# A change to a kernel

A Trainium2 kernel in raw Bass. Each change is traced through the code before it is run; then its result is given, and at the end why.

## The inputs

From the reference program:

~~~python
D_MODEL = 1024
BATCH = 1
SEQ = 512
DEPTH = 1
GRID_W = 64
CTX_LEN = 256
MIX_W = D_MODEL
GDN_W = MIX_W // 2
GDN_DK = 128
GDN_DV = 128
GDN_HEADS = GDN_W // GDN_DV
SSM_W = MIX_W - GDN_W
SSM_HEADDIM = 64
SSM_HEADS = SSM_W // SSM_HEADDIM
SSM_GROUPS = 2
SSM_STATE = 128
SHORT_CONV = 3
CHUNK = 64
D_FF = ((8 * D_MODEL // 3 + 127) // 128) * 128
FFN_CONV = 3
EPS = 1e-6
GDN_SPLITS = (GDN_HEADS * GDN_DK, GDN_HEADS * GDN_DK, GDN_HEADS * GDN_DV, GDN_W, 2 * GDN_HEADS, 2 * GDN_HEADS)
SSM_SPLITS = (SSM_W, SSM_W, SSM_GROUPS * SSM_STATE, SSM_GROUPS * SSM_STATE, 2 * SSM_HEADS)
IN_DIM = sum(GDN_SPLITS) + sum(SSM_SPLITS)
GDN_CONV_CH = 2 * GDN_HEADS * GDN_DK + GDN_HEADS * GDN_DV
SSM_CONV_CH = SSM_W + 2 * SSM_GROUPS * SSM_STATE
DEPTH_2 = 2
Q_BLOCK = 128
N_A = DEPTH_2 // 2
N_B = DEPTH_2 - N_A
ALPHA = (2.0 * DEPTH_2) ** 0.25
BETA = (8.0 * DEPTH_2) ** -0.25
A_HEAD_DIM = 64
A_HEADS = D_MODEL // A_HEAD_DIM
LORA_W = 64
LORA_A = 64
LORA_G = 128
def setup_inputs(seed=0):
    out = dict(first_inputs(seed))
    for name, value in second_inputs(seed + 1).items():
        if name != "x":
            out[name + "_2"] = value
    return out
def setup_inputs(seed=0):
    import zlib
    import numpy as np
    out = dict(_drawn_inputs(seed))
    spreads = {}
    factors = {'ctx': 3.745,
     'c_ctx': 5.155,
     'b_ada': 3.844,
     'norm1_g': 2.746,
     'gdn_norm_g': 6.624,
     'ssm_conv_b': 7.277,
     'ssm_D': 35.432,
     'ssm_norm_g': 4.793,
     'norm2_g': 3.63,
     'ffn_conv_b': 8.0,
     'a_w1_2': 8.0,
     'a_w2_2': 8.0,
     'a_a0_2': 7.003,
     'a_k_k_2': 19.452,
     'a_k_a_2': 5.488,
     'a_lnx_g_2': 5.904,
     'a_lnx_b_2': 8.0,
     'b_subln_g_2': 5.179}
    for name, (base, spread) in spreads.items():
        noise = np.random.default_rng([zlib.crc32(name.encode()), seed]).standard_normal(out[name].shape)
        drawn = base * np.exp(spread * noise) if base else spread * noise
        out[name] = jnp.asarray(drawn.astype(out[name].dtype))
    for name, factor in factors.items():
        out[name] = (out[name] * factor).astype(out[name].dtype)
    return out
~~~

## The kernel

This version passes the check below. Parts that the changes do not touch are left out, as marked.

~~~python
from collections import namedtuple
from contextlib import ExitStack
import numpy as np
import concourse.bass as bass
from concourse import mybir
F32 = mybir.dt.float32
ALU = mybir.AluOpType
ACT = mybir.ActivationFunctionType
AX = mybir.AxisListType
def named(**items):
    return namedtuple("Named", list(items))(**items)
class Program:
# ... lines 13 to 15 left out
P = 128
D = 1024
KD = D // P
SEQ = 512
CTX = 256
TOK = SEQ + CTX
# ... lines 22 to 25 left out
KF = DFF // P
# ... lines 27 to 35 left out
NEG = -1e30
RING = 3
# ... lines 38 to 66 left out
def bucket_onehot():
# ... lines 68 to 71 left out
    b = np.where(rel > 0, 16, 0) + np.where(n < 8, n, np.minimum(large, 15))
# ... lines 73 to 85 stand in the diff
    order += [(w, i) for w in ("w_r", "w_k") for i in range(2)] + [("lora", 0)] + [("w_v", i) for i in range(2)]
    order += [("w_o", i) for i in range(2)]
    order += [("mlp_up0", i) for i in range(8)] + [("mlp_down0", i) for i in range(8)]
    order += [("w_kv", i) for i in range(4)] + [("w_q", i) for i in range(2)]
    order += [("w_o2", i) for i in range(2)]
    order += [("mlp_up1", i) for i in range(8)] + [("mlp_down1", i) for i in range(8)]
    return order
def build(nc, t, out):
    g = Program(nc, t, out)
    with ExitStack() as ctx:
        def sb(name, n):
            return ctx.enter_context(nc.sbuf_tensor(name, [P, n], F32))
        def sem(name):
            return ctx.enter_context(nc.semaphore(name))
        ring = sb("weight_ring", RING * SLOT)
        g.slots = [ring[:, i * SLOT:(i + 1) * SLOT] for i in range(RING)]
# ... lines 102 to 107 left out
        g.psum = ctx.enter_context(nc.psum_tensor("psum", [P, 4096], F32))
        g.banks = [g.psum[:, 512 * i:512 * (i + 1)] for i in range(8)]
# ... lines 110 to 112 left out
        g.landed = [sem(f"weights_landed{i}") for i in range(RING)]
        g.acc_ready = sem("acc_ready")
        g.acc_free = sem("acc_free")
        g.ada_ready = sem("ada_ready")
        g.mod_staged = sem("mod_staged")
        g.mod_turned = sem("mod_turned")
# ... lines 119 to 125 stand in the diff
                g.release.append((g.ada_ready, adas))
            else:
                groups += {"lora": 3, "down_a": 1, "down_b": 1, "mlp_down0": 1, "mlp_down1": 1}.get(name, 4)
                g.release.append((g.acc_ready, groups))
        g.loaded = 0
        g.used = 0
        for stage in STAGES:
            stage(g)
def view(g, at, *shape):
    n = int(np.prod(shape))
    v = g.arena[:, at:at + n]
    assert at + n <= 35712, (at, n)
    if len(shape) == 2:
        v = v.rearrange("p (a b) -> p a b", b=shape[1])
    if len(shape) == 3:
        v = v.rearrange("p (a b c) -> p a b c", b=shape[1], c=shape[2])
    return v
# ... lines 143 to 150 left out
def stream_weights(g, sp, chunks, ahead=RING):
    end = min(g.used + chunks + ahead, len(g.order))
    for n in range(g.loaded, end):
        if n >= RING:
            sp.wait_ge(*g.release[n - RING])
        name, i = g.order[n]
        src = g.t[name][i]
        sp.dma_start(g.slots[n % RING][:, 0:src.shape[1]], src).then_inc(g.landed[n % RING], 16)
    g.loaded = end
def chunk_at(g, pe, n, kt, cols):
    pe.wait_ge(g.landed[n % RING], 16 * (n // RING + 1))
    return g.slots[n % RING][:, 0:kt * cols].rearrange("p (k m) -> p k m", k=kt)
# ... lines 163 to 167 left out
        for off, rhs, width in parts:
# ... lines 169 to 184 left out
def stage_norm1(g):
    nc = g.nc
    with ExitStack() as ctx:
# ... lines 188 to 194 left out
        cs = view(g, CS_AT, KD, 32)
# ... lines 196 to 199 left out
        with nc.Block() as block:
            @block.sync
            def _(sp):
                sp.dma_start(cv[:, :, :], g.t["cc"]).then_inc(s.cond_in, 16)
                sp.dma_start(xc[:, 0:4, :], g.t["xc"][:, 0:4, :]).then_inc(s.x_in, 16)
                sp.dma_start(g.consts[:, 0:FIRST_CONSTS], g.t["consts"][:, 0:FIRST_CONSTS]).then_inc(s.consts_in, 16)
# ... lines 206 to 214 stand in the diff
            def _(pe):
# ... lines 216 to 231 left out
            def _(act):
                act.wait_ge(s.cond_in, 16)
                act.wait_ge(s.padded, 1)
                act.activation(cs[:, :, 0:2], cv[:, :, :], ACT.Silu).then_inc(s.c_silu, 1)
# ... lines 236 to 247 left out
            def _(dve):
                dve.memset(cs[:, :, :], 0.0).then_inc(s.padded, 1)
# ... lines 250 to 272 left out
                dve.wait_ge(s.gain, 2)
# ... lines 274 to 279 stand in the diff
def first_gain(g, dve, gain, ks, done):
    part = gain[:, ks, :]
# ... lines 282 to 285 left out
CS_AT = SMALL_AT - 32 * KD
GAIN_AT = 33024
def mod_chunk(g, pe, n, i, cs):
    w = chunk_at(g, pe, n, KD, 512)
    bank = g.banks[7]
    cols = slice((i % 4) * P, (i % 4 + 1) * P)
    for k in range(KD):
        for j in range(4):
            mm = pe.matmul(bank[32 * j:32 * j + 32, cols], cs[:, k, :], w[:, k, j * P:(j + 1) * P],
                           start=(k == 0), stop=(k == KD - 1), skip_group_check=True)
    mm.then_inc(g.ada_ready, 1)
def mod_bank(g, part):
    return g.banks[7 if part == 2 else 6]
def mod_turn(g, pe, staged, part, blocks=range(4)):
# ... lines 300 to 302 left out
def mod_rows(g, part, blocks=slice(0, 4)):
# ... lines 304 to 306 left out
    bias = bcast(g.v.b_ada[:, 16 * part:16 * part + 16].rearrange("p (i j) -> p i j", j=4)[:, blocks], 3, [P, n, 4, 2])
# ... lines 308 to 310 left out
class Chain:
    def __init__(self, eng, sem):
        self.eng, self.sem, self.n = eng, sem, 0
    def __call__(self, ins):
        ins.then_inc(self.sem, 1)
        self.n += 1
        self.eng.wait_ge(self.sem, self.n)
# ... lines 318 to 321 left out
RAW_AT = 35712 - 192
# ... lines 323 to 328 stand in the diff
    for name, n, both, at in (("k", 4, 1, 4), ("v", 4, 1, 8), ("q", 4, 0, 0)):
        tiles += [(name, i, both, g.v.gdn_cw, 12, at + i, None) for i in range(n)]
    for name, n, both, at in (("xs", 4, 1, 0), ("B", 2, 1, 4), ("C", 2, 0, 6)):
        tiles += [(name, i, both, g.v.ssm_cw, 8, at + i, at + i) for i in range(n)]
# ... lines 333 to 338 left out
    cs = view(g, CS_AT, KD, 32)
# ... lines 340 to 348 left out
    jobs = [(*tok[i], c) for i, cs_ in ((0, range(6)), (1, range(4)), (2, range(6)), (3, range(3)), (1, (4, 5)), (3, (3, 4, 5)))
# ... lines 350 to 371 left out
    with ExitStack() as ctx:
        s = stage_sems(g, ctx, "consts_late", "mod_sum", "gain", "weighed", "h_done", "small_rows", "rows_out", "small_ready", "small_out", "centre", "tap", "conv_done",
                       "silu_done", "mod_done", "sq", "sums", "var", "root", "inv", "spread", "unit", "turned", "copied",
# ... lines 375 to 389 stand in the diff
                for j in range(4, 12):
                    c, done = late_ada(j), 10 * (j - 4)
                    w = g.slots[c % RING][:, :].rearrange("p (k n) -> p k n", k=KD)
                    pool.wait_ge(g.landed[c % RING], 16 * (c // RING + 1))
# ... lines 394 to 400 left out
            def _(pe):
                def first_products(w):
                    for k_ in range(KD):
                        pe.wait_ge(s.h_done, 2 * (k_ + 1))
                        for i in range(3):
                            for off, lo, width in ((0, CTX, SEQ), (1, 0, CTX)):
                                mm = pe.matmul(g.banks[2 * ((group0 + i) % 3) + off][:, 0:width], w[:, k_, i * P:(i + 1) * P],
                                               h[:, k_, lo:lo + width], start=(k_ == 0), stop=(k_ == KD - 1))
# ... lines 409 to 417 stand in the diff
                    if j == 8:
                        pe.wait_ge(g.mod_staged, 3)
                    pe.wait_ge(s.weighed, 10 * (j - 3))
                    w = g.slots[late_ada(j) % RING][:, 0:1024].rearrange("p (k n) -> p k n", k=2)
                    cols = slice((j % 4) * P, (j % 4 + 1) * P)
                    for k_ in (0, 1):
                        for q_ in range(4):
# ... lines 425 to 431 stand in the diff
                    for off, lo, width in ((0, CTX, SEQ), (1, 0, CTX))[:1 + tiles[i][2]]:
                        for k_ in range(KD):
                            mm = pe.matmul(g.banks[2 * (group % 3) + off][:, 0:width], w[:, k_, (i % 4) * P:(i % 4 + 1) * P],
                                           h[:, k_, lo:lo + width], start=(k_ == 0), stop=(k_ == KD - 1))
                    mm.then_inc(g.acc_ready, 1)
# ... lines 437 to 501 left out
                def gate_totals():
                    pe.wait_ge(s.unit, 8)
                    pe.wait_ge(s.cum_exp, 5)
                    for r, h_ in enumerate(halves):
                        pe.matmul(g.banks[5 + r][:, 0:48].rearrange("p (c n) -> p c n", c=NC), g.c.ones[h_, :],
                                  g_decay[h_, :, :], start=True, stop=True).then_inc(s.cum, 1)
                def turns(first, end):
# ... lines 509 to 525 stand in the diff
                            norm_sums(1)
                        if (i, m) == (5, 0):
# ... lines 528 to 545 left out
                        if (i, m) == (6, 2):
                            turns(19, 23)
# ... lines 548 to 555 stand in the diff
                        pe.wait_ge(s.small_out, 1)
# ... lines 557 to 565 left out
            def _(act):
                for k_ in range(KD):
                    if k_ == 4:
                        act.wait_ge(s.gain, 2)
                    for side, lo, hi in ((1, 0, CTX), (0, CTX, TOK)):
                        act.activation(h[:, k_, lo:hi], h[:, k_, lo:hi], ACT.Identity,
                                       bias=g.mod[:, k_, side:side + 1],
                                       scale=gain[:, k_, side:side + 1]).then_inc(s.h_done, 1)
                def silu_of(i):
                    name, m, both = tiles[i][0:3]
                    act.wait_ge(s.conv_done, i + 1)
                    width = TOK if both else SEQ
                    act.activation(dst[name][:, m, :], acc[:, i % 3, 0:width], ACT.Silu).then_inc(s.silu_done, 1)
                def small_rows():
                    act.wait_ge(s.small_rows, 1)
                    act.activation(raw_rows[:, 0, :], g.banks[6][:, 0:P], ACT.Copy).then_inc(s.rows_out, 1)
                    act.activation(raw_rows[0:64, 1, :], g.banks[7][0:64, 0:P], ACT.Copy).then_inc(s.rows_out, 1)
                def small_tokens():
                    act.wait_ge(s.small_ready, 1)
                    act.activation(raw[:, :, :], g.banks[6][:, 256:448].rearrange("p (c n) -> p c n", c=NC),
                                   ACT.Copy).then_inc(s.small_out, 1)
                def softplus():
# ... lines 588 to 590 left out
                    act.activation(sp_[:, :, 0:24], az[:, :, 0:24], ACT.Exp, scale=-1.0).then_inc(s.small_a, 1)
                    act.activation(neg_a, g.v.a_log, ACT.Exp).then_inc(s.small_a, 1)
                    act.wait_ge(s.small_a, 3)
                    act.activation(sp_[:, :, 0:24], sp_[:, :, 0:24], ACT.Ln, bias=1.0).then_inc(s.small_a, 1)
# ... lines 595 to 604 left out
                def copy_turned(first, end):
                    for j in range(first, end):
# ... lines 607 to 612 left out
                        act.activation(to[:, c, :], g.banks[1 + 2 * (j % 2)][:, 0:n * P], ACT.Copy).then_inc(s.copied, 1)
# ... lines 614 to 623 left out
                for i, (name, m, both, cw, step, at, cb) in enumerate(tiles[:n_conv]):
# ... lines 625 to 627 left out
                    for off, lo, width in sides(both):
                        bias = g.v.ssm_cb[:, cb:cb + 1] if cb is not None else 0.0
                        act.activation(acc[:, i % 3, lo:lo + width], g.banks[2 * ((group0 + i) % 3) + off][:, 0:width],
                                       ACT.Identity, bias=bias,
                                       scale=cw[:, step + at:step + at + 1]).then_inc(s.centre, 1)
# ... lines 633 to 667 left out
            def _(dve):
# ... lines 669 to 695 left out
                def take_sums(b):
                    first, end, at = batches[b]
                    scale = float(P) if b == 2 else 1.0
# ... lines 699 to 710 left out
                def take_turned(j):
                    to, src, n, c = jobs[j]
                    dve.wait_ge(s.turned, j + 1)
                    if j == 10:
                        dve.wait_ge(s.spread, 8)
                        dve.wait_ge(s.small_v, 8)
                        dve.wait_ge(s.gates, 3)
                    dve.tensor_copy(to[:, c, :], g.banks[1 + 2 * (j % 2)][:, 0:n * P]).then_inc(s.taken, 1)
# ... lines 719 to 762 left out
                inverse_norms()
# ... lines 764 to 772 stand in the diff
                dve.tensor_tensor(g_tail[:, :, :], g_tail[:, :, :], g_beta[:, :, :], ALU.mult).then_inc(s.tails, 1)
                dve.wait_ge(s.tails, 2)
# ... lines 775 to 781 stand in the diff
def turned_halves(ap, lvl, which):
# ... lines 783 to 815 left out
def stage_mixers(g):
# ... lines 817 to 828 left out
    ltm = [view(g, 7168 + 512 * i, 8, 64) for i in range(2)]
# ... lines 830 to 836 stand in the diff
    gms = r2[:, 0:1024].rearrange("p (h n) -> p h n", h=8)
    hs = [r2[:, 512 * d:512 * d + 512] for d in (0, 1)]
    mts = [r0[:, 3072:4096].rearrange("p (h n) -> p h n", h=8), r2[:, 1024:2048].rearrange("p (h n) -> p h n", h=8)]
    tmp = r2[:, 1024:1536]
    dtx = [r2[:, 2048 + 512 * d:2560 + 512 * d].rearrange("p (h n) -> p h n", h=8) for d in (0, 1)]
# ... lines 842 to 857 left out
    def masked(i, lvl):
# ... lines 859 to 867 left out
    with ExitStack() as ctx:
# ... lines 869 to 871 left out
        with nc.Block() as block:
# ... lines 873 to 876 left out
            def _(pool):
# ... lines 878 to 905 left out
                def tt_init(i):
                    pool.wait_ge(s.ltm, masked(i, 0))
# ... lines 908 to 1184 left out
            def _(act):
# ... lines 1186 to 1190 left out
                def keys_scaled(i):
                    if i >= 1:
                        act.wait_ge(s.p, 8 * i)
                    for d in (0, 1):
                        for head in range(4):
                            b = 4 * d + head
                            act.activation(kde[:, d, head, :], k_tok[:, VISIT[d][i], head * P:(head + 1) * P], ACT.Copy,
                                           scale=g_tail[:, i, b:b + 1]).then_inc(s.kde, 1)
# ... lines 1199 to 1402 left out
def rms_act(g, act, s, inv, dst, gain, bias):
    act.wait_ge(s.var, 1)
    act.activation(inv, inv, ACT.Sqrt).then_inc(s.root, 1)
    for k in range(KD):
        act.wait_ge(s.scaled, k + 1)
        act.activation(dst[:, k, :], dst[:, k, :], ACT.Identity, bias=bias(k) if bias else 0.0,
                       scale=gain(k)).then_inc(s.normed, 1)
# ... lines 1410 to 1425 left out
    chunk0, group0 = g.used, g.groups
# ... lines 1427 to 1577 left out
    half = SEQ // 2
# ... lines 1579 to 1583 left out
    p1, u2, v = (view(g, FFN_P1_AT + 512 * i, 2, half) for i in range(3))
# ... lines 1585 to 1589 left out
    ALL = UP + 8
    chunk0, group0 = g.used, g.groups
# ... lines 1592 to 1629 left out
                def product(c, i, left, right):
                    up, r = c < UP, c if c < UP else UP + (c - UP) // 2
                    first, last = up or (c - UP) % 2 == 0, up or (c - UP) % 2 == 1
                    if first and r >= 1:
                        if i == 0:
                            pe.wait_ge(s.p1, r)
                        elif i == 6:
                            pe.wait_ge(g.acc_free, free_groups(r))
                        elif i == 5 and r > UP:
                            pe.wait_ge(s.added, 3 * (r - UP))
                        else:
                            pe.wait_ge(s.took, 6 * (r - 1) + (0, 1, 3, 5, 2, 6)[i])
                    for pair in ((0, 1) if up else (0,)):
                        for j in range(depth(c)):
                            if c == 0 and pair == 0 and i < 2:
                                pe.wait_ge(s.normed, 4 * i + j + 1)
                            mm = pe.matmul(g.banks[i][:, pair * half:(pair + 1) * half], left[:, j, pair * P:(pair + 1) * P],
                                           right(j), start=first and j == 0, stop=last and j == depth(c) - 1)
                    if i < 6:
                        mm.then_inc(s.prod, 1)
                    else:
                        mm.then_inc(g.acc_ready, 4 if up else 1)
# ... lines 1652 to 1922 left out
    chunk0, group0 = g.used, g.groups
    near, far = slice(0, HALF), slice(HALF, SEQ)
    side = [view(g, V_AT + 1024 * n, 4, HALF) for n in range(4)]
    s1 = view(g, 20480, 4, 256)
    p1, u2, v_ = (view(g, 21504 + 512 * n, 2, HALF) for n in range(3))
# ... lines 1928 to 1971 left out
                def product(c, i, left, right):
                    if c == 1:
                        if i != 1:
                            pe.wait_ge(g.acc_free, group0 + 4)
                    elif i == 0:
                        pe.wait_ge(s.p1, c - 1)
                    elif i == 6:
                        pe.wait_ge(g.acc_free, group0 + 4 * c)
                    else:
                        pe.wait_ge(s.took, 6 * (c - 2) + (0, 1, 3, 5, 2, 6)[i])
                    for pair in (0, 1):
                        cols = slice(pair * P, (pair + 1) * P)
                        for j in range(4):
                            mm = pe.matmul(g.banks[i][:, pair * HALF:(pair + 1) * HALF], left[:, j, cols], right[:, j, :],
                                           start=j == 0, stop=j == 3)
                    if i < 6:
                        mm.then_inc(s.prod, 1)
                    else:
                        mm.then_inc(g.acc_ready, 4)
# ... lines 1991 to 2200 left out
    prod, e_inv, e_t, ysq = sig, ls, lr, ls
# ... lines 2202 to 2217 left out
        both = psum[:, :].rearrange("p (b n) -> p b n", b=8)[:, first:first + step + 1:step, :]
# ... lines 2219 to 2849 left out
NORM_STAT_AT, SQUARE_AT, SHIFT_AT, FIRST_AT, TOTAL_AT = 12288, 12800, 13824, 14336, 14464
# ... lines 2851 to 2861 left out
def residual_product(g, src, begun=(), three=(0, 2, 4)):
# ... lines 2863 to 2865 left out
    total, power = view(g, TOTAL_AT, SEQ), view(g, TOTAL_AT + SEQ, SEQ)
    chunk0, group0 = g.used, g.groups
    quarters = range(4)
    banks = [g.banks[three[m % 3]] for m in range(KD)]
# ... lines 2870 to 2958 left out
HEAD_SEMS = ("var", "root", "inv", "mean_all", "inv_all", "centred", "scaled", "normed")
# ... lines 2960 to 2966 left out
def head_act(g, act, s, n):
# ... lines 2968 to 2970 left out
    for k in range(KD):
        act.wait_ge(s.scaled, k + 1)
        act.activation(x[:, k, :], x[:, k, :], ACT.Identity, bias=g.v.ln_b[:, 8 * n + k:8 * n + k + 1],
                       scale=g.v.ln_g[:, 8 * n + k:8 * n + k + 1]).then_inc(s.normed, 1)
# ... lines 2975 to 2996 left out
HALF = SEQ // 2
def mlp(g, norm):
# ... lines 2999 to 3003 left out
    p1, u2, v = (view(g, at, 2, HALF) for at in (MLP_P1_AT, MLP_U2_AT, MLP_V_AT))
    chunk0, group0 = g.used, g.groups
    UP, ALL = 8, 16
# ... lines 3007 to 3011 left out
    total, power = ([at[:, HALF * h:HALF * h + HALF] for h in (0, 1)] for at in (g.c.lvl, g.c.scan))
# ... lines 3013 to 3023 left out
    with ExitStack() as ctx:
# ... lines 3025 to 3036 left out
        with nc.Block() as block:
# ... lines 3038 to 3041 left out
            def _(pe):
                def product(c, i, left, right):
                    up, r = c < UP, c if c < UP else UP + (c - UP) // 2
                    first, last = up or c % 2 == 0, up or c % 2 == 1
                    if first and r >= 1:
                        if i == 0:
                            pe.wait_ge(s.p1, r)
                        elif i == 6:
                            pe.wait_ge(g.acc_free, free_groups(r))
                        elif i == 5 and r > UP:
                            pe.wait_ge(s.added, 3 * (r - UP))
                        else:
                            pe.wait_ge(s.took, 6 * (r - 1) + (0, 1, 3, 5, 2, 6)[i])
                    for pair in ((0, 1) if up else (0,)):
                        k = 4 if up else 8
                        for j in range(k):
                            if c == 0 and pair == 0 and i < 2:
                                pe.wait_ge(s.normed, 4 * i + j + 1)
                            mm = pe.matmul(g.banks[i][:, pair * HALF:(pair + 1) * HALF], left[:, j, pair * P:(pair + 1) * P],
                                           right(j), start=first and j == 0, stop=last and j == k - 1)
                    if i < 6:
                        mm.then_inc(s.prod, 1)
                    else:
                        mm.then_inc(g.acc_ready, 4 if up else 1)
# ... lines 3066 to 3095 left out
                for c in range(ALL):
                    a11, a12, a21, a22, s1 = quads(c)
                    landed(pe, c)
                    if c < UP:
                        b11, b21, b22 = (lambda j: x[:, j, lo]), (lambda j: x[:, 4 + j, lo]), (lambda j: x[:, 4 + j, hi])
                        r1, r2, r3, r4 = (lambda j, t=t: t[:, j, :] for t in up_t)
                    else:
# ... lines 3103 to 3106 left out
                        r1, r2, r4 = (lambda j: t1[:, j0 + j, :]), (lambda j: t2[:, j0 + j, :]), (lambda j: t4_of(j0 + j))
# ... lines 3108 to 3197 left out
            def _(dve):
# ... lines 3199 to 3202 left out
                def up_first(c):
                    dve.wait_ge(s.p1, c + 1)
                    dve.wait_ge(s.prod, 6 * c + (2 if c else 3))
                    dve.tensor_tensor(rows_of(c, 0)[:, :, lo], half_bank(1), p1, ALU.add).then_inc(s.took, 1)
                def up_others(c):
                    dve.wait_ge(s.prod, 6 * c + 5)
                    dve.tensor_tensor(u2, half_bank(4), p1, ALU.add).then_inc(s.took, 1)
# ... lines 3210 to 3238 left out
                def down_first(m):
# ... lines 3240 to 3243 left out
                    dve.wait_ge(s.p1, r + 1)
                    dve.tensor_tensor(x[:, m, lo], x[:, m, lo], p1[:, 0, :], ALU.add).then_inc(s.added, 1)
                def down_others(m):
# ... lines 3247 to 3249 left out
                    dve.tensor_tensor(u2_, g.banks[4][:, lo], p1[:, 0, :], ALU.add).then_inc(s.took, 1)
# ... lines 3251 to 3272 left out
                def add_up(m):
                    for n in range(4 * m, 4 * m + 4):
                        h = parts[n][1]
                        if m > 0 or n >= 2:
                            if m == 0:
                                dve.wait_ge(s.shifted, 4)
                            else:
                                part_ready(dve, n)
                                dve.wait_ge(s.total, n - 3)
                            dve.tensor_tensor(total[h], total[h] if m else part(n - 2), part(n), ALU.add).then_inc(s.total, 1)
# ... lines 3283 to 3333 left out
Q_AT, PROB_AT, REV_AT, O_AT = 0, 12288, 16384, 28160
LAM_AT = 32256
NH = 8
NEAR = 2 * P
SCALE = 64 ** -0.5
QKV_SIDE_AT = (20480, 21504, 22528, 13312)
QKV_S1_AT, QKV_P1_AT = 14336, 29696
def stage_qkv(g):
# ... lines 3342 to 3344 left out
    rev = view(g, REV_AT, NH, NEAR)
# ... lines 3346 to 3351 left out
    p1, u2, v_ = (view(g, QKV_P1_AT + 512 * n, 2, HALF) for n in range(3))
    chunk0, group0 = g.used, g.groups
    ALL = 6
# ... lines 3355 to 3357 left out
    def landed(eng, c):
        eng.wait_ge(g.landed[(chunk0 + c) % RING], 16 * ((chunk0 + c) // RING + 1))
    def values(c):
        return c in (2, 3)
    def out_part(c, half, toks):
        if values(c):
            return v[:, 2 * toks:2 * toks + 2, 512 * half + 256 * (c - 2):512 * half + 256 * (c - 2) + 256]
        rows_ = (k if c < 2 else q)[:, 4 * half + 2 * (c % 2):4 * half + 2 * (c % 2) + 2, :]
# ... lines 3366 to 3372 stand in the diff
                sp.dma_start(onehot[0:32, :], g.t["onehot"]).then_inc(s.tables, 16)
                sp.dma_start(table[0:32, :], g.t["rel_bias"]).then_inc(s.tables, 16)
                sp.wait_ge(s.line_sb, 2)
                sp.dma_start(rel, line[0:NH, :]).then_inc(s.line_out, 16)
                sp.wait_ge(s.line_out, 16)
                sp.dma_start(rev[:, :, :], windows).then_inc(s.rev, 16)
                stream_weights(g, sp, ALL)
                sp.wait_ge(s.rev, 16)
            @block.tensor
            def _(pe):
                def product(c, i, left, right):
                    if c >= 1:
                        if i == 0:
                            pe.wait_ge(s.p1, c)
                        elif i == 6:
                            pe.wait_ge(g.acc_free, group0 + 4 * c)
                        else:
                            pe.wait_ge(s.took, 6 * (c - 1) + (0, 1, 3, 5, 2, 6)[i])
                    elif i == 6:
                        pe.wait_ge(s.line_sb, 2)
                    for pair in (0, 1):
                        cols = slice(pair * P, (pair + 1) * P)
                        for j in range(4):
                            if c == 0 and pair == 0 and i < 2:
                                pe.wait_ge(s.normed, 4 * i + j + 1)
                            bank = g.banks[i][:, pair * HALF:(pair + 1) * HALF]
                            if values(c):
                                mm = pe.matmul(bank, right[:, j, cols], left[:, j, :], start=j == 0, stop=j == 3)
                            else:
                                mm = pe.matmul(bank, left[:, j, cols], right[:, j, :], start=j == 0, stop=j == 3)
                    if i < 6:
                        mm.then_inc(s.prod, 1)
                    else:
                        mm.then_inc(g.acc_ready, 4)
                def bias_line():
                    pe.wait_ge(s.tables, 32)
# ... lines 3409 to 3414 stand in the diff
                    a11, a12, a21, a22, s1 = quads(c)
                    landed(pe, c)
# ... lines 3417 to 3426 stand in the diff
                    pe.wait_ge(s.w_sums, 4 * c + 2)
# ... lines 3428 to 3437 stand in the diff
                    pe.wait_ge(s.w_sums, 4 * c + 4)
                    product(c, 6, a12, b22)
# ... lines 3440 to 3468 left out
            def _(act):
                head_act(g, act, s, 1)
                act.wait_ge(s.line, 1)
                act.activation(line[0:NH, 0:512], g.banks[6][0:NH, :], ACT.Copy).then_inc(s.line_sb, 1)
                act.activation(line[0:NH, 512:640], g.banks[7][0:NH, 0:128], ACT.Copy).then_inc(s.line_sb, 1)
                for c in range(ALL):
                    act.wait_ge(s.prod, 6 * c + 1)
# ... lines 3476 to 3482 stand in the diff
            @block.vector
            def _(dve):
                chain = Chain(dve, s.chain)
# ... lines 3486 to 3492 stand in the diff
                        dve.wait_ge(s.took, 6 * c)
                        dve.wait_ge(g.acc_free, group0 + 4 * c)
                    dve.wait_ge(s.p1, c + 1)
                    dve.wait_ge(s.prod, 6 * c + (2 if c else 3))
                    add(c, out_part(c, 0, 0), 1, p1).then_inc(s.took, 1)
                    dve.wait_ge(s.prod, 6 * c + 5)
                    add(c, u2, 4, p1).then_inc(s.took, 1)
# ... lines 3500 to 3524 left out
                dve.tensor_reduce(lam[:, 0:2], lprod[:, :, :], AX.X, ALU.add).then_inc(s.lam, 1)
                for c in range(1, ALL):
# ... lines 3527 to 3530 left out
                        chain(dve.tensor_scalar(lam[:, 3:4], lam[:, 2:3], -LAMBDA_INIT, None, ALU.add))
# ... lines 3532 to 3538 stand in the diff
    g.groups += 4 * ALL
HEADS_OUT = [(k_, m) for m in range(3) for k_ in range(4)]
HEADS_BANKS = (0, 2, 3)
def stage_attention(g):
    nc = g.nc
    q, k, v = view(g, Q_AT, KD, SEQ), view(g, K_AT, KD, SEQ), view(g, V_AT, 4, D)
    rev, o, out = view(g, REV_AT, NH, NEAR), view(g, O_AT, NH, 4, P), view(g, Q_AT, KD, SEQ)
# ... lines 3546 to 3548 left out
    lam, gain = view(g, LAM_AT + 3, 1), view(g, LAM_AT + 4, 1)
    units = [(h, i) for h in range(NH) for i in range(4)]
# ... lines 3551 to 3556 stand in the diff
            turns["unit", it - 3] = len(turns)
        if early <= it < early + 4:
            turns["head", it - early] = len(turns)
    for h in range(4, NH):
        turns["head", h] = len(turns)
    with ExitStack() as ctx:
        s = stage_sems(g, ctx, "gain", "chain", "scores", "top", "max", "exp", "attn", "turned", "copied", "values", "sq",
                       "oev", "var", "root", "rinv", "scaled")
        with nc.Block() as block:
            @block.sync
            def _(sp):
                stream_weights(g, sp, 0)
            @block.tensor
            def _(pe):
                def scores(u):
# ... lines 3572 to 3586 stand in the diff
                    pe.wait_ge(s.attn, u + 1)
# ... lines 3588 to 3610 left out
                def early_out(times):
                    w = chunk_at(g, pe, g.used, KD, 512)
                    for k_, m in ahead[:times]:
                        pe.wait_ge(s.exp, 2 * n - (0 if m else 2))
# ... lines 3615 to 3630 left out
                for h in range(4, NH):
                    turn_head(h)
            @block.scalar
            def _(act):
# ... lines 3635 to 3646 stand in the diff
                    act.wait_ge(s.turned, t + 1)
                    if u >= 2:
                        act.wait_ge(s.values, u - 1)
                    act.activation(turned[u % 2][:, 0:i + 1, :],
                                   g.banks[4 + t % 2][:, 0:(i + 1) * P].rearrange("p (j n) -> p j n", n=P),
                                   ACT.Copy).then_inc(s.copied, 1)
                def square(u):
# ... lines 3654 to 3657 left out
                    act.activation(junk, o[:, h, i, :], ACT.Square,
                                   accum_out=power[:, u:u + 1]).then_inc(s.sq, 1)
                def root(half):
                    act.wait_ge(s.var, half + 1)
                    part = var[:, 16 * half:16 * half + 16]
                    act.activation(part, part, ACT.Sqrt).then_inc(s.root, 1)
                def head_out(h):
                    t = turns["head", h]
                    act.wait_ge(s.turned, t + 1)
                    act.activation(out[:, h, :], g.banks[4 + t % 2][:, :], ACT.Copy, scale=gain).then_inc(s.copied, 1)
# ... lines 3668 to 3684 left out
            def _(dve):
                chain = Chain(dve, s.chain)
                dve.tensor_scalar(gain, g.v.subln, 1.0 - LAMBDA_INIT, None, ALU.mult).then_inc(s.gain, 1)
# ... lines 3688 to 3697 stand in the diff
                    dve.wait_ge(s.exp, 2 * (u + 1))
# ... lines 3699 to 3701 left out
                    p0, p1 = prob[u % 4][:, 0, 0:width], prob[u % 4][:, 1, 0:width]
                    dve.scalar_tensor_tensor(p0, p1, coef[:, u:u + 1], p0, ALU.mult, ALU.add).then_inc(s.attn, 1)
# ... lines 3704 to 3707 left out
                def variance(half):
                    part = slice(16 * half, 16 * half + 16)
                    dve.wait_ge(s.sq, 16 * (half + 1))
# ... lines 3711 to 3713 left out
                def inverse(half):
                    part = slice(16 * half, 16 * half + 16)
                    dve.wait_ge(s.root, half + 1)
                    dve.reciprocal(var[:, part], var[:, part]).then_inc(s.rinv, 1)
                def scale(h):
# ... lines 3719 to 3741 left out
def stage_last_norm(g):
    x = view(g, X_AT, KD, SEQ)
    with ExitStack() as ctx:
        s = stage_sems(g, ctx, *HEAD_SEMS)
# ... lines 3746 to 3784 left out
def layout(i):
    w_in = i["w_in"][0]
# ... lines 3787 to 3808 left out
    return dict(
# ... lines 3810 to 3813 left out
        ada=tiled(i["w_ada"][0], 512), w_in=tiled(np.concatenate([k, v, q, xs, bc, zg, zs], 1), 512),
# ... lines 3815 to 3834 left out
~~~

## The check

Each version is built for the chip and then run in the instruction-level simulator with its race detector on. The run must end, and the outputs must be finite and agree with the reference within bounds. A version can fail by a data race, a semaphore race, a deadlock, NaN or inf, wrong values, a read of memory that it has not written, or a refusal by the build. The simulator fills memory that was never written with NaN and refuses most reads of bytes that still belong to an earlier tile.

## Change 1, to the kernel above

~~~diff
--- before.py
+++ after.py
@@ -73,13 +73,11 @@
     assert (b[rel <= -P] == 15).all()
     rows = np.arange(32)[:, None]
     return np.ascontiguousarray((rows == b[None, :]).astype(np.float32) - (rows == 15))
-LATE_ADAS = ((4,), (5,), (6,), (7,), (8,), (9,), (10, 11))
 def weight_order():
-    order = [("ada", 0), ("ada", 2), ("w_in", 0), ("ada", 1), ("ada", 3)]
-    for i, adas in enumerate(LATE_ADAS):
-        if i:
-            order.append(("w_in", i))
-        order += [("ada", j) for j in adas]
+    order = [("ada", j) for j in (0, 2, 1, 3, 4, 5)]
+    for i in range(2, 7):
+        order += [("w_in", i), ("ada", i + 4)]
+    order.append(("ada", 11))
     order += [("w_out", i) for i in range(2)]
     order += [("gate_up", i) for i in range(DFF // 256)]
     order += [(part, i) for i in range(4) for part in ("down_a", "down_b")]
@@ -119,7 +117,8 @@
         g.stored = sem("output_stored")
         g.groups = 0
         g.order = weight_order()
-        g.release, groups, adas = [], 0, 0
+        g.early_landed = [sem(f"early_landed{i}") for i in (0, 1)]
+        g.release, groups, adas = [], 8, 0
         for name, i in g.order:
             if name == "ada":
                 adas += 1
@@ -206,9 +205,11 @@
                 sp.dma_start(xc[:, 4:8, :], g.t["xc"][:, 4:8, :]).then_inc(s.x_rest, 16)
                 stream_weights(g, sp, 2, 0)
                 sp.dma_start(g.vecs[:, :], g.t["vecs"]).then_inc(s.vecs_in, 16)
+                sp.dma_start(early_weights(g, 0), g.t["w_in"][0].rearrange("p (k n) -> p k n", k=KD)).then_inc(g.early_landed[0], 16)
                 stream_weights(g, sp, 3, 0)
                 sp.dma_start(small[:, :, :], g.t["w_small"]).then_inc(s.small_in, 16)
-                stream_weights(g, sp, 5, 0)
+                stream_weights(g, sp, 4, 0)
+                sp.dma_start(early_weights(g, 1), g.t["w_in"][1].rearrange("p (k n) -> p k n", k=KD)).then_inc(g.early_landed[1], 16)
                 sp.wait_ge(s.vecs_in, 16)
                 sp.wait_ge(s.small_in, 16)
             @block.tensor
@@ -274,6 +275,9 @@
                 dve.wait_ge(s.scaled, KD)
         g.h = h
         g.used += 2
+EARLY_AT = (17408, 26624)
+def early_weights(g, i):
+    return view(g, EARLY_AT[i], KD, 512)
 def stage_columns(g, dve, first):
     both = [ap[:, :].rearrange("p (i t n) -> p i t n", i=2, t=2)[:, :, first, :] for ap in (g.mod_staging, g.banks[7])]
     return dve.tensor_copy(*both)
@@ -323,6 +327,7 @@
 VISIT = (tuple(range(NC)), tuple(reversed(range(NCX))) + tuple(reversed(range(NCX, NC))))
 def stat(g, name, *shape):
     return view(g, STAT_AT + STATS_AT[name][0], *shape)
+LATE_SUMS_AFTER = ((1, 0), (1, 2), (2, 1), (4, 0), (5, 0), (6, 0), (6, 1), (6, 2))
 def stage_in_proj(g):
     nc = g.nc
     tiles = []
@@ -375,15 +380,15 @@
                        "taken", "small_v", "small_a", "gates", "cum", "cum_exp", "tails")
         chunk0, group0 = g.used, g.groups
         def w_in_at(i):
-            return chunk0 + (2 + 2 * i if i else 0)
+            return chunk0 + 2 * i
         def late_ada(j):
-            return chunk0 + (16 if j == 11 else 2 * j - 5)
+            return chunk0 + (2 if j == 4 else 14 if j == 11 else 2 * j - 7)
         with nc.Block() as block:
             @block.sync
             def _(sp):
-                stream_weights(g, sp, 5, 0)
+                stream_weights(g, sp, 3, 0)
                 sp.dma_start(g.consts[:, FIRST_CONSTS:NCONST], g.t["consts"][:, FIRST_CONSTS:NCONST]).then_inc(s.consts_late, 16)
-                stream_weights(g, sp, 17, 1)
+                stream_weights(g, sp, 15, 1)
                 sp.wait_ge(s.consts_late, 16)
             @block.gpsimd
             def _(pool):
@@ -409,9 +414,9 @@
                             if k_ == KD - 1:
                                 mm.then_inc(g.acc_ready, 1)
                         if k_ == 1:
-                            mod_chunk(g, pe, chunk0 + 1, 1, cs)
+                            mod_chunk(g, pe, chunk0, 1, cs)
                         if k_ == 2:
-                            mod_chunk(g, pe, chunk0 + 2, 3, cs)
+                            mod_chunk(g, pe, chunk0 + 1, 3, cs)
                             pe.wait_ge(g.mod_staged, 2)
                             mod_turn(g, pe, staged, 0, (1, 3))
                 def late_sums(j):
@@ -425,7 +430,7 @@
                             mm = pe.matmul(g.banks[7][32 * q_:32 * q_ + 32, cols], g.c.ones[:, 0:32], w[:, k_, q_ * P:(q_ + 1) * P],
                                            start=(k_ == 0), stop=(k_ == 1), skip_group_check=True)
                     mm.then_inc(g.ada_ready, 1)
-                def product(n, w, i):
+                def product(w, i):
                     group = group0 + i
                     if i >= 3:
                         pe.wait_ge(g.acc_free, group - 2)
@@ -509,17 +514,20 @@
                     for j in range(first, end):
                         turn(j)
                 for i in range(7):
-                    n = w_in_at(i)
-                    w = chunk_at(g, pe, n, KD, 512)
+                    if i < 2:
+                        pe.wait_ge(g.early_landed[i], 16)
+                        w = early_weights(g, i)
+                    else:
+                        w = chunk_at(g, pe, w_in_at(i), KD, 512)
                     if i == 0:
                         first_products(w)
                         small_products()
                     for m in range(0 if i else 3, 4):
-                        product(n, w, 4 * i + m)
+                        product(w, 4 * i + m)
                         if i == 0:
                             small_turned()
-                        elif m == 1:
-                            late_sums(3 + i)
+                        if (i, m) in LATE_SUMS_AFTER:
+                            late_sums(4 + LATE_SUMS_AFTER.index((i, m)))
                         if (i, m) == (4, 2):
                             norm_sums(0)
                         if (i, m) == (4, 3):
@@ -548,8 +556,6 @@
                         if (i, m) == (6, 3):
                             gate_totals()
                             turns(23, len(jobs))
-                            late_sums(10)
-                            late_sums(11)
                             pe.wait_ge(g.mod_staged, 4)
                             mod_turn(g, pe, staged, 2)
                     if i == 4:
@@ -764,9 +770,11 @@
                 for i in range(len(rows)):
                     unit(i)
                 decays()
-                for j in range(10, len(jobs)):
+                for j in range(10, 19):
                     take_turned(j)
                 stage_modulation(12)
+                for j in range(19, len(jobs)):
+                    take_turned(j)
                 dve.wait_ge(s.cum_exp, 5)
                 dve.wait_ge(s.small_v, 8)
                 dve.tensor_tensor(dte[:, :, :], dte[:, :, :], dt[:, :, :], ALU.mult).then_inc(s.tails, 1)
@@ -775,7 +783,7 @@
                 add_modulation(2)
                 dve.wait_ge(s.taken, len(jobs) - 10)
                 dve.wait_ge(s.mod_done, 2)
-        g.used += 17
+        g.used += 15
         g.groups += 28
 def half_blocks(ap, lvl, which):
     return ap.rearrange("p (x t m) -> p x t m", t=2, m=1 << lvl)[:, :, which, :]
@@ -830,7 +838,7 @@
     t, xs = view(g, 8192, 8, 64), view(g, 8704, 8, 64)
     tt = [view(g, 9216 + 512 * i, 8, 64) for i in range(2)]
     tte, X, kde = view(g, 10240, 8, 64), view(g, 10752, 4, P), view(g, 11264, 2, 4, P)
-    r0, r2 = g.slots[0], g.slots[2]
+    r0, r2 = g.slots[(g.used + 1) % RING], g.slots[(g.used + 2) % RING]
     wt = r0[:, 0:1024].rearrange("p (q b n) -> p q b n", q=2, b=8)
     S = [r0[:, 1024 + 1024 * i:2048 + 1024 * i].rearrange("p (b n) -> p b n", b=8) for i in (0, 1)]
     qd = r0[:, 3072:4096].rearrange("p (d h n) -> p d h n", d=2, h=4)
@@ -3366,7 +3374,7 @@
         return rows_[:, :, (lo, hi)[toks]]
     with ExitStack() as ctx:
         s = stage_sems(g, ctx, "tables", "line", "line_sb", "line_out", "rev", "masked", "chain", "lam", "lam_exp", "w_sums", "side",
-                       "prod", "p1", "took", *HEAD_SEMS)
+                       "prod", "p1", "took", "near", "near_out", *HEAD_SEMS)
         with nc.Block() as block:
             @block.sync
             def _(sp):
@@ -3409,6 +3417,15 @@
                     pe.matmul(g.banks[6][0:NH, :], table[0:32, :], onehot[0:32, 0:512], start=True, stop=True)
                     pe.matmul(g.banks[7][0:NH, 0:128], table[0:32, :], onehot[0:32, 512:640],
                               start=True, stop=True).then_inc(s.line, 1)
+                def near_bias(c, pair):
+                    if c < ALL - 1:
+                        return
+                    if pair == 0:
+                        pe.wait_ge(s.masked, 1)
+                    else:
+                        pe.wait_ge(s.near_out, pair)
+                    pe.matmul(g.banks[7][:, :], g.c.flip, rev[:, 2 * pair:2 * pair + 2, :].rearrange("p h n -> p (h n)"),
+                              start=True, stop=True).then_inc(s.near, 1)
                 head_pe(g, pe, s)
                 b11, b21, b22 = x[:, 0:4, lo], x[:, 4:8, lo], x[:, 4:8, hi]
                 for c in range(ALL):
@@ -3417,10 +3434,12 @@
                     product(c, 0, a11, b11)
                     if c > 0:
                         product(c, 1, a12, b21)
+                    near_bias(c, 0)
                     pe.wait_ge(s.w_sums, 4 * c + 1)
                     if c == 0:
                         pe.wait_ge(s.side, 1)
                     product(c, 2, s1, side[0])
+                    near_bias(c, 1)
                     if c == 0:
                         product(c, 1, a12, b21)
                         bias_line()
@@ -3428,10 +3447,12 @@
                     if c == 0:
                         pe.wait_ge(s.side, 2)
                     product(c, 3, a21, side[2])
+                    near_bias(c, 2)
                     pe.wait_ge(s.w_sums, 4 * c + 3)
                     if c == 0:
                         pe.wait_ge(s.side, 3)
                     product(c, 4, a11, side[1])
+                    near_bias(c, 3)
                     if c == 0:
                         pe.wait_ge(s.side, 4)
                     product(c, 5, a22, side[3])
@@ -3476,7 +3497,12 @@
                     if c >= 1:
                         act.wait_ge(s.took, 6 * (c - 1) + 2)
                     act.activation(p1.rearrange("p a n -> p (a n)"), g.banks[0][:, :], ACT.Copy,
-                                   scale=1.0 if c < 4 else SCALE).then_inc(s.p1, 1)
+                                   scale=1.0 if c < 4 else -SCALE).then_inc(s.p1, 1)
+                    if c == ALL - 1:
+                        for pair in range(NH // 2):
+                            act.wait_ge(s.near, pair + 1)
+                            act.activation(rev[:, 2 * pair:2 * pair + 2, :].rearrange("p h n -> p (h n)"), g.banks[7][:, :], ACT.Copy,
+                                           scale=-1.0).then_inc(s.near_out, 1)
                     if c == 1:
                         act.wait_ge(s.lam, 1)
                         act.activation(lam[:, 0:2], lam[:, 0:2], ACT.Exp).then_inc(s.lam_exp, 1)
@@ -3486,7 +3512,7 @@
                 def add(c, out, bank, other):
                     both = g.banks[bank][:, :].rearrange("p (a n) -> p a n", a=2)
                     if c >= 4:
-                        return dve.scalar_tensor_tensor(out, both, SCALE, other, ALU.mult, ALU.add)
+                        return dve.scalar_tensor_tensor(out, both, -SCALE, other, ALU.mult, ALU.add)
                     return dve.tensor_tensor(out, both, other, ALU.add)
                 def take(c):
                     if c >= 1:
@@ -3532,7 +3558,7 @@
                     if c == 3:
                         dve.wait_ge(s.rev, 16)
                         dve.memset(rev[64:128, :, NEAR - 64:NEAR], NEG).then_inc(s.masked, 1)
-                dve.wait_ge(s.masked, 1)
+                dve.wait_ge(s.near_out, NH // 2)
                 dve.wait_ge(g.acc_free, group0 + 4 * ALL)
                 dve.wait_ge(s.took, 6 * ALL)
     g.used += ALL
@@ -3551,6 +3577,7 @@
     n = len(units)
     top = view(g, LAM_AT + 8, n, 2)
     sum0, sum1, ratio, coef, power, var = (view(g, LAM_AT + 8 + 2 * n + n * j, n) for j in range(6))
+    far = view(g, LAM_AT + 8 + 8 * n, n, 2)
     turns, early = {}, 24
     for it in range(n + 3):
         if it >= 3:
@@ -3572,15 +3599,12 @@
                     h, i = units[u]
                     width = (i + 1) * P
                     banks = [g.banks[2 * (u % 2) + m][:, 0:width] for m in (0, 1)]
-                    if u >= 2:
-                        pe.wait_ge(s.exp, 2 * (u - 1))
-                    near = min(width, NEAR)
                     for m in (0, 1):
+                        if u >= 2:
+                            pe.wait_ge(s.exp, 2 * (u - 2) + m + 1)
                         half = slice(64 * m, 64 * m + 64)
-                        pe.matmul(banks[m], q[half, h, i * P:(i + 1) * P], k[half, h, 0:width], start=True, stop=False)
-                    for m in (0, 1):
-                        pe.matmul(banks[m][:, width - near:width], g.c.flip, rev[:, h, NEAR - near:NEAR],
-                                  start=False, stop=True).then_inc(s.scores, 1)
+                        pe.matmul(banks[m], q[half, h, i * P:(i + 1) * P], k[half, h, 0:width], start=True,
+                                  stop=True).then_inc(s.scores, 1)
                 def turn(u):
                     h, i = units[u]
                     t = turns["unit", u]
@@ -3635,12 +3659,12 @@
                 def exponentials(u):
                     h, i = units[u]
                     width = (i + 1) * P
-                    act.wait_ge(s.max, u + 1)
                     if u >= 4:
                         act.wait_ge(s.turned, turns["unit", u - 4] + 1)
                     for m, total in ((0, sum0), (1, sum1)):
+                        act.wait_ge(s.max, 2 * u + m + 1)
                         act.activation(prob[u % 4][:, m, 0:width], g.banks[2 * (u % 2) + m][:, 0:width], ACT.Exp,
-                                       bias=top[:, u, m:m + 1], accum_out=total[:, u:u + 1]).then_inc(s.exp, 1)
+                                       bias=top[:, u, m:m + 1], scale=-1.0, accum_out=total[:, u:u + 1]).then_inc(s.exp, 1)
                 def copy_turned(u):
                     h, i = units[u]
                     t = turns["unit", u]
@@ -3688,10 +3712,17 @@
                 def maxima(u):
                     h, i = units[u]
                     both = g.psum[:, 1024 * (u % 2):1024 * (u % 2) + 1024].rearrange("p (m n) -> p m n", m=2)
+                    width = (i + 1) * P
+                    near = min(width, NEAR)
                     dve.wait_ge(s.scores, 2 * (u + 1))
-                    dve.tensor_reduce(top[:, u, :], both[:, :, 0:(i + 1) * P], AX.X, ALU.max).then_inc(s.top, 1)
-                    dve.wait_ge(s.top, u + 1)
-                    dve.tensor_scalar(top[:, u, :], top[:, u, :], -1.0, None, ALU.mult).then_inc(s.max, 1)
+                    if width > near:
+                        dve.tensor_reduce(far[:, u, :], both[:, :, 0:width - near], AX.X, ALU.min).then_inc(s.top, 1)
+                        dve.wait_ge(s.top, 2 * h + i - 1)
+                    for m in (0, 1):
+                        part = both[:, m, width - near:width]
+                        dve.tensor_tensor_reduce(part, part, rev[:, h, NEAR - near:NEAR], 1.0,
+                                                 far[:, u, m:m + 1] if width > near else -NEG, ALU.add, ALU.min,
+                                                 top[:, u, m:m + 1]).then_inc(s.max, 1)
                 def difference(u):
                     h, i = units[u]
                     width = (i + 1) * P
~~~

### Trace

1. Hunks in order.
   - `weight_order`: ring order becomes ada 0,2,1,3,4,5, then w_in 2..6 interleaved with ada 6..10, then ada 11. w_in 0 and 1 leave the ring.
   - `build`: two `early_landed` semaphores; `groups` starts at 8.
   - norm1: two DMAs into `early_weights` (arena 17408 and 26624, 4096 columns each); ring loads end at 4, not 5.
   - in_proj: new `w_in_at`, `late_ada`, stream counts, `LATE_SUMS_AFTER`; `stage_modulation(12)` moves before `take_turned(19..)`; `used += 15`.
   - mixers: `r0`, `r2` are computed from `g.used`.
   - qkv: `near_bias` in bank 7, semaphores `near` and `near_out`, ACT writes `rev` back negated, q is scaled by `-SCALE`.
   - attention: `far` is added, the bias matmuls go, DVE adds the bias in PSUM with a min, and `s.max` counts 2 per unit.

2. Do the chunk numbers agree? The order is 0 ada0, 1 ada2, 2 ada1, 3 ada3, 4 ada4, 5 ada5, 6 w_in2, 7 ada6, 8 w_in3, 9 ada7, 10 w_in4, 11 ada8, 12 w_in5, 13 ada9, 14 w_in6, 15 ada10, 16 ada11. Norm1 uses 2, so chunk0 = 2. `mod_chunk` takes 2 (ada1) and 3 (ada3). `w_in_at(2)` = 6 and `w_in_at(6)` = 14. `late_ada(4)` = 4, (5) = 5, (6) = 7, (10) = 15, (11) = 16. `used` ends at 17, the index of w_out 0. All agree.

3. Do the release counts agree? w_in2 gets 8+4 = 12, which is the `acc_ready` value after products 0..11. w_in6 gets 28, matching `g.groups += 28`. The ada counts follow the issue order 0,2,1,3,4..11.

4. Can the ring deadlock?
   - Norm1: chunk 3 waits `ada_ready` 1.
   - In_proj: chunk 4 waits ada 2, 5 waits ada 3, 6 waits ada 4, all met by norm1 and `first_products`.
   - Chunk 7 waits ada 5, given by `late_sums(4)` after (1,0). Chunk 8 waits ada 6, given by `late_sums(5)` after (1,2). Chunk 9 waits acc 12. Chunk 10 waits ada 7, from (2,1). Chunk 11 waits acc 16. Chunk 12 waits ada 8, from (4,0), before i = 5. Chunk 13 waits acc 20. Chunk 14 waits ada 9, from (5,0), before i = 6. Chunk 15 waits acc 24 and serves `late_sums(10)` at (6,1). Chunk 16 waits ada 10, from (6,0), and serves (6,2). Chunk 17 waits acc 28.
   Each need is produced earlier on the PE. Pool takes j in the same order and writes in place before `s.weighed`; the slot is reloaded only after `ada_ready`. No cycle appears in these lines.

5. Does `late_sums(4)` after (1,0) overwrite small rows still in bank 7? ACT copies `g.banks[7][0:64, 0:P]` into `raw_rows`, incrementing `rows_out`. `small_turned()` is called at (0,3), before (1,0), but its body and its wait are left out. Nothing printed shows a conflict.

6. Does `late_sums(8)` hang? It waits `mod_staged` 3 and now runs at (5,0), ahead of that trip's later blocks, instead of at (5,1). The staging needs `ada_ready` 8, given at (4,0). If DVE staged only after something PE issues in a (5,0) block, a cycle would form. DVE's place for this staging is left out. `norm_sums(1)` falls at (4,3), before it. This stays open, with no fault shown.

7. Does the moved `stage_modulation(12)` hang? DVE takes jobs 10..18, and turns up to 18 are issued before (6,2). DVE then needs `ada_ready` 12, which `late_sums(11)` gives at (6,2). That call stands before `turns(19, 23)` in the loop body. Even if turn 21 waits for take 19, the staging in front of it can finish. `mod_turn(g, pe, staged, 2)` comes after `mod_staged` 4. `jobs` has 6+4+6+3+2+3 = 24 entries, so the range 19..23 is complete. Closed.

8. Who owns the early regions? They are 17408..21504 and 26624..30720, inside 35712 and disjoint from `gain` at 33024. Each is written by one DMA on its own semaphore, and PE waits for 16, the full count the Trainium skill's DMA page asks for. Where `xc`, `acc` and the tile destinations lie is left out, so an overlap with k or v tiles written during products 4..7 cannot be excluded or shown.

9. Do the mixers' scratch slots meet a weight load? In_proj's last stream ends at 2+15+1 = 18, so chunk 17 lies in slot 2. `r0` is slot 18%3 = 0 and `r2` is slot 19%3 = 1. With the old `used` of 19 the formula gives slots 2 and 0, and w_out 0 had slot 1. Keeping `slots[2]` would have collided; the new expression avoids it. Their previous contents, chunks 15 and 16, end with late sums 10 and 11. Closed.

10. `near_bias` acts only at c = 5. Pair 0 waits `masked` 1, and DVE's memset itself waited `s.rev` 16, so DMA and mask precede the read. The matmul writes 2*256 = 512 columns, exactly bank 7. ACT waits `near` 1..4, reads bank 7 and overwrites the same pair of `rev` that PE has finished reading. Pair 1 waits `near_out` 1, pair 3 waits 3. No two engines share bank 7 at one time, which the PSUM page forbids. DVE ends on `near_out` 4.

11. Can ACT's four waits starve products 2..4 of c = 5? ACT has already issued `p1` number 6, and those products wait on `took` from DVE and on `w_sums`. DVE needs `p1` and `prod`. `near_bias(3)` follows product 4, whose old output was taken in round 4. Earlier bank 7 content, the bias line, was closed by `line_sb` 2 at product (0,6). No cycle among the visible waits.

12. Signs: q carries `-SCALE` both in `p1` and in `add`, and `rev` is -bias after the flip. The sum in PSUM is the negated score; its min is the negated max. ACT computes exp(-1*value + top), the intended exponential. Masked entries are near +1e30, so min ignores them and exp gives 0. q sums outside `add` are left out.

13. Attention banks: PE for unit u, map m waits exp 2(u-2)+m+1, the reader of bank 2*(u%2)+m. For u = 2, m = 0 that is 1; for u = 31, m = 1 it is 60. That exp waited max 2(u-2)+m+1, so the in-place DVE write precedes it. While ACT reads map 0, DVE works on map 1 in another bank. `early_out` still waits 62 or 64. Closed.

14. `s.top` rises only at i = 2 and 3. The wait `2 * h + i - 1` gives 1,2 for h = 0 and 15,16 for h = 7. The scalar `far` is thus written and visible, the hazard the Vector page warns about. `s.max` is 2 per unit, and exp waits 2u+m+1.

15. Operand rules for `tensor_tensor_reduce`: one PSUM tensor, one SBUF tensor, fp32 output to PSUM, [P,1] scalar. The PSUM page allows one PSUM tensor input. Width 128 uses rev columns 128..256, wider units all 256. `far` covers 32520..32584, beyond the six 32-wide vectors ending at 32520. Some of the stage's other views are left out. The Trainium skill does not give the builder's argument order for this call.

16. Weighing. Every count, slot and bank that can be traced closes. The riskiest new access is the in-place DVE add in the score banks, closed by `pe.wait_ge(s.exp, 2 * (u - 2) + m + 1)` and `act.wait_ge(s.max, 2 * u + m + 1)`. Unseen arena neighbours of `EARLY_AT` (a race) and the place of staging 3 (a hang) are possible but unsupported by printed lines. The forecast is a pass.

Verdict before the run: it passes the check (chance of passing: 73 in 100).

### Result

The version passed the check. It also gave the right result on a Trainium2 chip.

## Why change 1 passed

A near version failed with a data race:

~~~text
RaceCondition: Single-core race (core 0)
WRITE(weight_ring) without proper synchronization with prior op WRITE(weight_ring) that updates weights_landed2 to 96, but this WRITE only waited on weights_landed2 >= 80. The prior op is SDMA packets on HWDGE queue of SP (qSPDynamicHW) engines 0,1,2,3,4,5,6,7,8,9,10,11,12,13,14,15 (#26 on engine 0).
Prior Instruction I-322 :  SP DMACopy wait:S[acc_ready]>=28 out=[dt.float32@weight_ring_set+8192:[[12288, 128], [1, 4096]]] in=[dt.float32@in_w_out_set:[[4096, 128], [1, 4096]]] queue=qSPDynamicHW mode=Copy oob_is_err=True cce_op=AluOpType.bypass single_packet=False ant_dge_precooked=True  update:S[weights_landed2]+=16
[cut]
~~~

From that version to this one:

~~~diff
--- before.py
+++ after.py
@@ -839,5 +839,5 @@
     tt = [view(g, 9216 + 512 * i, 8, 64) for i in range(2)]
     tte, X, kde = view(g, 10240, 8, 64), view(g, 10752, 4, P), view(g, 11264, 2, 4, P)
-    r0, r2 = g.slots[0], g.slots[2]
+    r0, r2 = g.slots[(g.used + 1) % RING], g.slots[(g.used + 2) % RING]
     wt = r0[:, 0:1024].rearrange("p (q b n) -> p q b n", q=2, b=8)
     S = [r0[:, 1024 + 1024 * i:2048 + 1024 * i].rearrange("p (b n) -> p b n", b=8) for i in (0, 1)]
~~~

The place most easily broken is the mixers' scratch in the weight ring. By the code, two chunks leave the ring, so `g.used` on entering `stage_mixers` is 2 + 15 = 17, where it was 19. In-projection's `stream_weights(g, sp, 15, 1)` already loads chunk 17, `w_out` 0, into slot 17 % 3 = 2. Scratch must therefore be the other two slots. `r0, r2 = g.slots[(g.used + 1) % RING], g.slots[(g.used + 2) % RING]` gives slots 0 and 1. Before the change chunk 19 sat in slot 1, so slots 0 and 2 were free.

The near version kept `g.slots[0], g.slots[2]`. Its message fits chunk 17: I-322 reads `in_w_out_set`, writes at `weight_ring_set+8192` (slot 2 with 4096 columns per slot), waits `acc_ready` 28, the release of `w_in` 6 (chunk 14), and raises `weights_landed2` to 16 * (17 // 3 + 1) = 96. The other write waited only for 80, the value of chunk 14. It is likely a mixers write through `r2`; the message is cut before naming it.

The deciding rule, from the message, is that a write over a DMA's destination must wait for that DMA's completion. The Trainium skill's DMA page agrees: the full increment shows that the data has landed.

The trace in hindsight. The forecast was right. Step 9 decided it: it puts chunk 17 in slot 2 and the scratch in slots 0 and 1, and says that keeping `slots[2]` would have collided, as the near version did. Recounted: chunks 6 to 16, releases 12 and 28, 24 jobs, exp waits 1 and 60, top waits 1, 2, 15 and 16, `far` from 32520 to 32584.

Steps 5, 6, 7, 8, 12 and 15 rested partly on left-out lines or an unstated argument order. The result settles for this version the small rows in bank 7, the place of staging 3, the neighbours of `EARLY_AT`, the remaining q sums, and the legality of `tensor_tensor_reduce`. Step 16 ranked the in-place score add as riskiest; no run shows a version with those waits removed.

To carry over. When chunks are taken out of a rotating weight ring, recompute the slot of the chunk prefetched across the stage boundary, and check that scratch borrowed from the ring uses only the other slots.
